# A change to a kernel

A Trainium2 kernel in raw Bass. Each change is traced through the code before it is run; then its result is given, and at the end why.

## The inputs

From the reference program:

~~~python
D_MODEL = 1024
BATCH = 1
SEQ = 512
DEPTH = 1
DEC_BATCH = 8
DEC_SEQ = 8
PAST_LEN = 256
PAGE_SIZE = 128
D_RNN = D_MODEL
LRU_BLOCKS = 16
LRU_BLOCK = D_RNN // LRU_BLOCKS
LRU_CONV = 4
LRU_C = 8.0
ATT_PATTERNS = ((128, 1), (512, 4), (2048, 16))
N_GROUPS = len(ATT_PATTERNS)
HEADS_PER_GROUP = 4
HEAD_DIM = 128
ATT_W = N_GROUPS * HEADS_PER_GROUP * HEAD_DIM
ATT_OUT = HEADS_PER_GROUP * HEAD_DIM
ATT_Q_BLOCK = 128
D_FF = 3 * D_MODEL
FFN_CONV = 3
N_IN = 2 * D_RNN + 3 * ATT_W + 2 * D_MODEL
IN_SPLITS = (D_RNN, 2 * D_RNN, 2 * D_RNN + ATT_W, 2 * D_RNN + 2 * ATT_W,
             2 * D_RNN + 3 * ATT_W, 2 * D_RNN + 3 * ATT_W + D_MODEL)
NORM_EPS = 1e-6
NEG_BIG = -1e30
kernel_name = 'hawk_dilated_swa_convffn_step'
~~~

The reference program's inputs, by name, type and shape:

~~~text
x_prompt: float32 [1, 512, 1024]
x_sample: float32 [8, 8, 1024]
state_lru_h: float32 [1, 8, 1024]
state_lru_conv: float32 [1, 8, 3, 1024]
cache_k_g0: float32 [1, 8, 128, 4, 128]
cache_v_g0: float32 [1, 8, 128, 4, 128]
cache_k_g1: float32 [1, 8, 256, 4, 128]
cache_v_g1: float32 [1, 8, 256, 4, 128]
cache_k_g2: float32 [1, 8, 256, 4, 128]
cache_v_g2: float32 [1, 8, 256, 4, 128]
state_ffn_conv: float32 [1, 8, 2, 6144]
norm1_g: float32 [1, 1024]
w_in: float32 [1, 1024, 8704]
conv_a_w: float32 [1, 4, 1024]
conv_a_b: float32 [1, 1024]
lru_wa: float32 [1, 16, 64, 64]
lru_ba: float32 [1, 1024]
lru_wx: float32 [1, 16, 64, 64]
lru_bx: float32 [1, 1024]
lru_lambda: float32 [1, 1024]
q_norm_g: float32 [1, 3, 128]
k_norm_g: float32 [1, 3, 128]
w_br_a: float32 [1, 1024, 1024]
w_br_b: float32 [1, 512, 1024]
w_out: float32 [1, 1024, 1024]
norm2_g: float32 [1, 1024]
w_up: float32 [1, 1024, 6144]
conv_f_w: float32 [1, 3, 6144]
conv_f_b: float32 [1, 6144]
w_down: float32 [1, 3072, 1024]
~~~

## The kernel

This version passes the check below. Parts that the changes do not touch are left out, as marked.

~~~python
from contextlib import ExitStack
import concourse.bass as bass
from concourse import mybir
F32 = mybir.dt.float32
F32R = mybir.dt.float32r
ALU = mybir.AluOpType
ACT = mybir.ActivationFunctionType
AX_X = mybir.AxisListType.X
P = 128
D = 1024
KT = D // P
SEQ = 512
NB, NT = 8, 8
NS = NB * NT
TOK = SEQ + NS
HALF = TOK // 2
PAST = 256
NG, NH, HD = 3, 4, 128
GW = NG * HD
AW = NG * NH * HD
# ... lines 21 to 23 left out
XA0, GA0, Q0, K0, V0, GTA0, GTB0 = 0, D, 2 * D, 2 * D + AW, 2 * D + 2 * AW, 2 * D + 3 * AW, 3 * D + 3 * AW
# ... lines 25 to 32 left out
STRIP, SLOTS = 32, 2
DIA = SLOTS * P + NT * SLOTS
CLS = (0, P, HALF, HALF + P)
V_CW, V_CB, V_BA, V_BX, V_LAM, V_N1, V_N2, V_SC, V_H0 = 0, 4, 5, 6, 7, 8, 9, 10, 34
V_N = 42
F_W, F_B, F_S, F_N = 0, 3, 4, 20
FPK, SPK = 6, 4
XPAD, XSEQ = 3, 3 + NT
XS0 = XPAD + SEQ
XW = XS0 + NB * XSEQ
LW = XW - XPAD
UPAD, USEQ = 2, 2 + NT
US0 = UPAD + SEQ
UW = US0 + NB * USEQ
CW = UW - UPAD
NRAW, NSPL = 3, 6
NTL = 5
NSLOT = 3 * NTL
U_GA = 9 * NH
U_LRU = U_GA + KT
U_BB = U_LRU + 3 * KT
U_BA = U_BB + KT
U_OUT = U_BA + KT
U_FFN = U_OUT + KT
U_ALL = U_FFN + 2 * FT + 3 * KT
NPAIR, NRND = FT, 3
PPR = NPAIR // NRND
def ring(u):
    return u % NSPL if u < U_GA else (u - U_GA) % 2
def parts(u):
    return u + 1 + 3 + (u >= U_BA)
def rows_tiles(t):
    return (t + 1) - (t + 1) // NTL
def up_unit(i):
    return U_FFN + 2 * i + KT * min((i - 1) // PPR if i else 0, NRND - 1)
def down_unit(r, m):
    pairs = min((r + 1) * PPR + 1, NPAIR)
    return U_FFN + 2 * pairs + KT * r + m
def ffn_steps():
    for i in range(NPAIR):
        yield "up", i, 0
        for r in range(NRND):
            if i == min((r + 1) * PPR, NPAIR - 1):
# ... lines 76 to 83 stand in the diff
    w_br_a = t["w_br_a"][0].rearrange("(k p) n -> p k n", p=P)
    w_br_b = t["w_br_b"][0].rearrange("(k p) n -> p k n", p=P)
    w_out = t["w_out"][0].rearrange("(k p) n -> p k n", p=P)
    w_up = t["w_up"][0].rearrange("(k p) n -> p k n", p=P)
    w_down = t["w_down"][0].rearrange("(k p) n -> p k n", p=P)
    out = t["out"]
    def cols(w, c, k0=0, kn=KT):
        return w[:, k0:k0 + kn, c:c + P]
    units = []
    for hp in range(NH):
        for base in (K0, Q0, V0):
            for g in range(NG):
                units.append(cols(w_in, base + (g * NH + hp) * HD))
    for m in range(KT):
        units.append(cols(w_in, GTA0 + m * P))
    for c in range(KT):
        units += [cols(w_in, XA0 + c * P), cols(w_in, GA0 + c * P), cols(w_in, GTB0 + c * P)]
    for m in range(KT):
        units.append(cols(w_br_b, m * P, 0, NH))
    for m in range(KT):
        units.append(cols(w_br_a, m * P))
    for m in range(KT):
        units.append(cols(w_out, m * P))
    for kind, i, m in ffn_steps():
        if kind == "up":
            assert up_unit(i) == len(units)
            units += [cols(w_up, i * P), cols(w_up, DFF + i * P)]
        else:
            assert down_unit(i, m) == len(units)
            units.append(cols(w_down, m * P, i * PPR, PPR))
    assert len(units) == U_ALL
    nkt = [u.shape[1] for u in units]
    x_rows = t["x_prompt"][0].rearrange("(i r) d -> r i d", r=NCLS)
    x_srows = t["x_sample"].rearrange("b t d -> (b t) d")
    ctx = ExitStack()
    with ctx:
        def sem(name):
            return ctx.enter_context(nc.semaphore(name))
        def at(start, name, shape, dt=F32):
            return nc.alloc_sbuf_tensor_at(name, shape, dt, offset=start)
        KB = 1024
        o_const = 16512
        o_vt = o_const + 1056
# ... lines 127 to 198 left out
        sg_a = at(o_r, "sg_a", [P, KT, TOK])
# ... lines 200 to 243 left out
        ps = [ctx.enter_context(nc.psum_tensor(f"ps{i}", [P, 1024], F32)) for i in range(4)]
        pu = [ps[1], ps[0]]
        acc = [p[:, :].rearrange("p (h n) -> p h n", h=2)[:, :, 0:HALF] for p in pu]
        TQ, SC, TRN = ps[1], ps[2], ps[3]
# ... lines 248 to 264 left out
        sc_ps, sc_read, mx_ready, p_ready, pT_ps, pT_ready = (sem(x) for x in ("sc_ps", "sc_read", "mx_ready", "p_ready", "pT_ps", "pT_ready"))
        o_ps, r_ready, o_ready, at_ps, at_ready = (sem(x) for x in ("o_ps", "r_ready", "o_ready", "at_ps", "at_ready"))
# ... lines 267 to 269 left out
        kcT_ps, kcT_used = sem("kcT_ps"), sem("kcT_used")
        kcT_rdy = [sem("kcT_rdy0"), sem("kcT_rdy1")]
        gw_zero, gw_in = sem("gw_zero"), sem("gw_in")
        l_link, xa_pad, xc_rdy, gate_ps, l_gr, gate_read = (sem(x) for x in ("l_link", "xa_pad", "xc_rdy", "gate_ps", "l_gr", "gate_read"))
        as_rdy, aa_rdy, a2_rdy, m2_rdy, mul_rdy, y_rdy, y_hi_rdy, y_lo_rdy = (sem(x) for x in ("as_rdy", "aa_rdy", "a2_rdy", "m2_rdy", "mul_rdy", "y_rdy", "y_hi_rdy", "y_lo_rdy"))
        lst_rdy, lst_ps, lrow_rdy, l_out = sem("lst_rdy"), sem("lst_ps"), sem("lrow_rdy"), sem("l_out")
        sga_rdy, mg_rdy, mg_hi_rdy, mg_lo_rdy = (sem(x) for x in ("sga_rdy", "mg_rdy", "mg_hi_rdy", "mg_lo_rdy"))
        x2_in, x2_ps, x2_cp, sq2_rdy, sq_added, sq2_hi_rdy, sq2_lo_rdy, sq2_used, x2_pad = (sem(x) for x in (
            "x2_in", "x2_ps", "x2_cp", "sq2_rdy", "sq_added", "sq2_hi_rdy", "sq2_lo_rdy", "sq2_used", "x2_pad"))
        ones_rdy = sem("ones_rdy")
        root2_rdy, rinv2_rdy, xg2_hi, xg2_lo = (sem(x) for x in ("root2_rdy", "rinv2_rdy", "xg2_hi", "xg2_lo"))
        u_pad, f_link, cg_rdy, gl_rdy, cv_rdy, gm_rdy, g_hi_rdy, g_lo_rdy = (sem(x) for x in ("u_pad", "f_link", "cg_rdy", "gl_rdy", "cv_rdy", "gm_rdy", "g_hi_rdy", "g_lo_rdy"))
        fst_rdy, fst_ps, frow_rdy, f_out = sem("fst_rdy"), sem("fst_ps"), sem("frow_rdy"), sem("f_out")
        yt_ps, yt_rdy, y_out = sem("yt_ps"), sem("yt_rdy"), sem("y_out")
        def diag(row):
            slots = row.rearrange("p (s n) -> p s n", n=P + NT)[:, :, 0:P]
            return slots.rearrange("p s (j n) -> p s j n", n=STRIP)[:, :, :, 0:NT]
        def strip(row, s, j):
            return row[:, s * P + j * STRIP:s * P + (j + 1) * STRIP]
        def strips(ap):
            used = ap.rearrange("p (j n) -> p j n", n=STRIP)[:, :, 0:SLOTS * NT]
            return used.rearrange("p j (s t) -> p s j t", t=NT)
        def by_batch(ap):
            return ap.rearrange("p (s j t) -> p s j t", s=SLOTS, t=NT)
        def halves(b):
            return b.rearrange("p (h n) -> p h n", h=2)
        def prompt(b):
            return halves(b)[:, :, 0:2 * P].rearrange("p h (r i) -> p h r i", r=2)
        def sample(b):
            return halves(b)[:, :, 2 * P:HALF].rearrange("p h (b t) -> p h b t", t=NT)
        def acc_prompt(a):
            return a[:, :, 0:2 * P].rearrange("p h (r i) -> p h r i", r=2)
        def acc_sample(a):
            return a[:, :, 2 * P:HALF].rearrange("p h (b t) -> p h b t", t=NT)
        def in_classes(b):
            return b.rearrange("p (i h r) -> p h r i", h=2, r=2)
        def group(b, w):
            return b.rearrange("p (g d) -> p g d", d=w)
        def gbank(tl):
            return ps[0][:, 512 * (tl % 2):512 * (tl % 2) + GW]
        def feature_bank(g):
            return TQ[:, 0:SEQ] if g == 0 else SC[:, 512 * (g - 1):512 * g]
        def sample_features(g):
            return TQ[:, SEQ + g * P:SEQ + g * P + NS]
# ... lines 314 to 320 stand in the diff
            return TRN[:, 512 * (b % 2):512 * (b % 2) + 512]
        def seqs(ap, width):
            return ap.rearrange("p (b n) -> p b n", n=width)
        def done(eng, u):
            if u < U_GA:
                eng.wait_ge(tile_done, NTL * (u // 3 + 1))
            else:
                eng.wait_ge(unit_done, u - U_GA + 1)
        def freed(u):
            return (u - U_GA) // 2
        def taken(eng, u):
            eng.wait_ge(acc_free[u % 2], freed(u) + 1)
        block = ctx.enter_context(nc.Block())
        @block.sync
        def _(sp):
            def load(u):
                if u >= NRAW:
                    sp.wait_ge(lo_ready, parts(u - NRAW))
                if u == U_BA:
                    for k, s in ((slice(0, 4), raw_in[u % NRAW]), (slice(4, KT), raw_late)):
                        sp.dma_start(w_raw[:, u % NRAW, k, :], units[u][:, k, :]).then_inc(s, 16)
                    return
                sp.dma_start(w_raw[:, u % NRAW, 0:nkt[u], :], units[u]).then_inc(raw_in[u % NRAW], 16)
            def load_half(u, q):
                k = slice(4 * q, 4 * q + 4)
                sp.dma_start(w_raw[:, u, k, :], units[u][:, k, :]).then_inc((raw_in, raw_half)[q][u], 16)
            sp.dma_start(x_tok[:, 0, :], x_rows[0]).then_inc(x_in[0], 16)
            sp.dma_start(const[:, :], t["consts"][:, 0:C_PM]).then_inc(s_const, 16)
            for u in range(3):
                load_half(u, 0)
            sp.dma_start(x_tok[:, 1, :], x_rows[1]).then_inc(x_in[1], 16)
            for u in range(3):
                load_half(u, 1)
            for r in range(2, NCLS):
                sp.dma_start(x_tok[:, r, :], x_rows[r]).then_inc(x_in[r], 16)
            sp.dma_start(x_tok[0:NS, NCLS, :], x_srows).then_inc(x_in[NCLS], 16)
            for u in range(3, 6):
                load(u)
            sp.dma_start(masks[:, :], t["consts"][:, C_PM:C_N]).then_inc(s_mask, 16)
            for u in range(6, U_ALL):
                load(u)
            def store_y(m, n0, n1):
                sp.dma_start(out[0][0].rearrange("(n p) d -> p n d", p=P)[:, n0:n1, m * P:(m + 1) * P],
                             y_tok[:, n0:n1, m * P:(m + 1) * P]).then_inc(y_out, 16)
# ... lines 365 to 375 left out
        def _(pool):
# ... lines 377 to 412 left out
            def store(hp, kv, g):
                buf = v_tok if kv else k_tok
                o_p, o_s = out[4 + 2 * g + kv][0, 0], out[13 + 2 * g + kv]
                s = kv_out[2 * g + kv]
# ... lines 417 to 451 left out
            pool.wait_ge(at_ready, 5 * NH)
# ... lines 453 to 490 left out
        def _(pe):
# ... lines 492 to 533 left out
                    for i, (part, x) in enumerate(((0, x_hi), (0, x_lo), (1, x_hi))):
                        for a in range(2):
                            last = mm(pu[u % 2][:, 512 * a:512 * a + HALF], w[:, part, k, :],
                                      x[:, k, HALF * a:HALF * (a + 1)],
                                      start=(k == 0 and i == 0), stop=(k == n - 1 and i == 2))
                last.then_inc(unit_done, 1)
            def x_to_features(r):
                if r >= 2:
                    pe.wait_ge(h_lo_rdy, r)
                bank = TRN if r % 2 else TQ
                rows = NS if r == NCLS else P
                for c in range(KT):
                    if c == 0 or (r == 0 and c == KT // 2):
                        pe.wait_ge(x_norm, r + 2 if r else 1 + 2 * c // KT)
                    last = tr(bank[:, c * rows:(c + 1) * rows], x_tok[0:rows, r, c * P:(c + 1) * P], ident[0:rows, 0:rows])
                    if r == 0 and c == KT // 2 - 1:
                        last.then_inc(xT_ps, 1)
                last.then_inc(xT_ps, 1)
            def warm(n):
                for _ in range(n):
                    mm(TRN[:, 512:512 + GW], sq[:, 0:P], sq[:, :], start=True, stop=True)
            def vector_rows():
                pe.wait_ge(s_nat, 16 * 10)
                for c in range(KT):
                    last = tr(TRN[:, c * V_N:(c + 1) * V_N], nat_v[:, c * P:(c + 1) * P], ident[0:V_N, 0:V_N])
                last.then_inc(vt_ps, 1)
            def ffn_vector_rows(i):
                if i == 0:
                    pe.wait_ge(s_nat_f, 48)
                    pe.wait_ge(vt_ready, 1)
                n = FPK * F_N
                for g in range(4):
                    last = tr(TRN[:, 512 * i + g * n:512 * i + (g + 1) * n], nat_f[:, 4 * i + g, :], ident[0:n, 0:n])
                if i == 1:
                    last.then_inc(vt_ps, 1)
            def to_features(hp, kv, g):
                n = 6 * hp + NG * kv + g
                pe.wait_ge(scaled, n + 1)
                if g == 0:
                    if n:
                        pe.wait_ge(tq_rdy, n)
                        pe.wait_ge(tqs_rdy, 2 * hp + kv)
                    else:
                        pe.wait_ge(s_zero, 1)
# ... lines 578 to 583 stand in the diff
            def cached_keys_T(hp, b):
                n = hp * NB + b
                pe.wait_ge(kc_in[n // 2 % 2], 80 * (n // NKC + 1))
                if b == 0:
                    pe.wait_ge(vt_ready, 2)
                    if hp:
                        pe.wait_ge(at_ready, 5 * hp)
                if n >= 2:
                    pe.wait_ge(kcT_rdy[n % 2], n // 2)
                for i in range(4):
                    last = tr(key_bank(b)[:, i * P:(i + 1) * P], kc[:, n % NKC, i, :], ident)
                last.then_inc(kcT_ps, 1)
            def cached_scores(hp, s):
                n = hp * NB + 4 * s + 3
                for p in range(2):
                    pe.wait_ge(kcT_rdy[p], (n + 1) // 2)
                if s == 0:
                    pe.wait_ge(tq_rdy, 6 * hp + 6)
                    pe.wait_ge(tqs_rdy, 2 * hp + 2)
                for g, c0, cn in ((0, 0, P), (1, P, 2 * P), (2, 3 * P, P)):
                    for j in range(4):
                        last = mm(SC[j * STRIP:(j + 1) * STRIP, c0:c0 + cn], strip(dia[:, g, :], s, j), kcT[:, j, c0:c0 + cn],
                                  start=(s == 0 and g == 0), stop=(s == SLOTS - 1), skip_group_check=True)
                last.then_inc(kcT_used, 4)
                if s == SLOTS - 1:
                    for g in range(NG):
                        last = mm(SC[:, 512 + g * NS:512 + (g + 1) * NS], qb[:, g, :], kT[:, g, SEQ:TOK], start=True, stop=True)
                    last.then_inc(sc_ps, 1)
            def scores(hp, i):
                e, r = hp * 5 + i, i - 1
                pe.wait_ge(sc_read, e)
                if i == 1:
                    pe.wait_ge(tq_rdy, 6 * hp + 6)
                rows = slice(r * P, (r + 1) * P)
                keys = kT[:, 0, 0:SEQ].rearrange("p (c i) -> p c i", c=NCLS)
                for j in range(4):
                    mm(SC[j * STRIP:(j + 1) * STRIP, 0:2 * P].rearrange("p (c i) -> p c i", c=NCLS),
                       qT[:, 0, r * P + j * STRIP:r * P + (j + 1) * STRIP], keys[:, :, window(j):window(j) + NWK],
                       start=True, stop=True)
                mm(SC[:, 2 * P:3 * P], qT[:, 1, rows], kT[:, 1, rows], start=True, stop=True)
                mm(SC[:, 3 * P:4 * P], qT[:, 2, rows], kT[:, 2, rows], start=True, stop=True).then_inc(sc_ps, 1)
            def probs_T(hp, i):
                e = hp * 5 + i
# ... lines 627 to 635 stand in the diff
                    for g in range(NG):
                        last = tr(TRN[0:NS, 512 + g * P:512 + (g + 1) * P], prob[:, 512 + g * NS:512 + (g + 1) * NS], ident)
                last.then_inc(pT_ps, 1)
            def values(hp, i):
# ... lines 640 to 646 stand in the diff
                    srcs = [(probT[:, (1 + g) * P:(2 + g) * P], v_tok[:, r, g, :]) for g in (1, 2)]
                else:
                    pe.wait_ge(g_free, rows_tiles(NSLOT * hp + 13))
                    pe.wait_ge(smp_rdy, 3 * hp + 3)
                    pe.wait_ge(vc_in, 16 * (3 + NB) * (hp + 1))
                    srcs = [(p_new[:, g * P:(g + 1) * P], v_tok[:, NCLS, g, :]) for g in range(NG)]
                for n, (p_, v_) in enumerate(srcs):
                    mm(o_bank(), p_, v_, start=(n == 0), stop=(n == len(srcs) - 1), skip_group_check=True)
                if i:
                    for n in range(2):
                        for j in range(4):
                            last = mm(o_bank()[j * STRIP:(j + 1) * STRIP, :], strip(probT[:, n * P:(n + 1) * P], 0, j),
                                      vs[:, window(j) // STRIP, n, :], start=False, stop=(n == 1), skip_group_check=True)
                else:
                    for s in range(SLOTS):
                        for n in range(4):
                            for j in range(4):
                                last = mm(o_bank()[j * STRIP:(j + 1) * STRIP, :], strip(dia[:, n, :], s, j),
                                          vc[:, 4 * s + j, n, :], start=False, stop=(s == SLOTS - 1 and n == 3),
                                          skip_group_check=True)
                last.then_inc(o_ps, 1)
            def out_T(hp, i):
                e = hp * 5 + i
# ... lines 670 to 677 stand in the diff
                 "A": cached_scores, "B": lambda hp, s: cached_scores(hp - 1, 1), "S": lambda hp, i: scores(hp - 1, i),
                 "P": lambda hp, i: probs_T(hp - 1, i), "V": lambda hp, i: values(hp - 1, i),
                 "O": lambda hp, i: out_T(hp - 1, i), "X": lambda hp, r: x_to_features(r),
                 "N": lambda hp, i: vector_rows(), "F": lambda hp, i: ffn_vector_rows(i)}[step[0]](hp, int(step[1]))
            pe.wait_ge(warm_rdy, 1)
            warm(4)
            pe.wait_ge(s_const, 16)
            pe.wait_ge(s_rows, 48)
            for a in range(2):
                last = mm(SC[:, 512 * a:512 * a + 512], ones[0:1, :], g1_row[0:1, 512 * a:512 * a + 512], start=True, stop=True)
            last.then_inc(row_ps, 1)
            warm(2)
            x_to_features(0)
            mm(gbank(1), ones[0:1, :], gk_row[0:1, :], start=True, stop=True)
            tr(ps[0][:, 512 + GW:512 + GW + NG], nat_q[:, :], ident[0:NG, 0:NG]).then_inc(row_ps, 1)
            warm(1)
            for hp in range(NH):
                for s in range(NSLOT):
                    steps = dict(OWN_PE.get(s, {}))
                    if hp:
                        steps.update(NEXT_PE.get(s, {}))
                    elif s in X_AT:
                        steps[X_AT[s]] = f"X{s + 1}"
                    elif s == 6:
                        steps[2] = "N0"
                    elif s == 8:
                        steps.update({2: "F0", 5: "F1"})
                    row_tile(hp, s, steps, {0: 3, 4: 6} if hp == s == 0 else {})
            def steps_of(names):
                for step in names.split():
                    attend(NH, step)
            for m in range(KT):
                if m == 0:
                    pe.wait_ge(tq_rdy, 6 * NH)
                    pe.wait_ge(tqs_rdy, 2 * NH)
                if m == 1:
                    pe.wait_ge(g_free, rows_tiles(NSLOT * NH - 1))
                    pe.wait_ge(smp_rdy, 3 * NH)
                unit(U_GA + m, h_hi, h_lo, None, {k: (lambda names=names: steps_of(names)) for k, names in NEXT_PE.get(m, {}).items()})
            def gate_products(c):
                if c == 0:
                    pe.wait_ge(gw_in, 64)
                    pe.wait_ge(at_ready, 5 * NH)
# ... lines 721 to 860 left out
        def _(act):
            A = act.activation
            def hi_split(u):
# ... lines 864 to 866 left out
                if NSPL <= u < U_GA:
                    done(act, u - NSPL)
                elif u >= U_GA:
                    done(act, u - 2 if u >= U_GA + 2 else u - NSPL)
# ... lines 871 to 886 left out
            def x_hi(r):
                bank = TRN if r % 2 else TQ
# ... lines 889 to 964 left out
            def take_probs_T(hp, i):
# ... lines 966 to 969 left out
                if i:
                    A(probT[:, :], TRN[:, 0:4 * P], ACT.Copy).then_inc(pT_ready, 1)
                else:
                    act.wait_ge(smp_rdy, 3 * hp + 3)
                    for n in range(4):
                        A(diag(dia[:, n, :]), strips(TRN[:, n * P:(n + 1) * P]), ACT.Copy)
                    A(p_new[0:NS, :], TRN[0:NS, 512:512 + GW], ACT.Copy).then_inc(pT_ready, 1)
            def take_out(hp, i):
                e = hp * 5 + i
                act.wait_ge(at_ps, e + 1)
                if i:
                    A(att[:, hp, CLS[i - 1]:CLS[i - 1] + P], oT_bank(), ACT.Copy).then_inc(at_ready, 1)
                else:
                    A(sample(att[:, hp, :]), strips(oT_bank()), ACT.Copy).then_inc(at_ready, 1)
            def split_ahead(hp, s):
                if 1 <= s % NTL <= 3:
                    u = 3 * (3 * hp + s // NTL + 1) + s % NTL - 1
                    if u < U_GA + 2:
                        hi_split(u)
            act.dma_start(g1_row[:, :], t["norm1_g"]).then_inc(s_rows, 16)
            act.dma_start(gk_row[:, :], t["k_norm_g"].rearrange("o g d -> o (g d)")).then_inc(s_rows, 16)
            act.dma_start(nat_q[:, :], t["q_norm_g"][0]).then_inc(s_rows, 16)
            act.preload_act_table_set("sqrt_and_others")
            act.wait_ge(s_const, 16)
            x_stat(0)
            for u in range(3):
                hi_half(u, 0)
            x_hi(0)
            x_stat(1)
            for u in range(3):
                hi_half(u, 1)
            x_hi(1)
            x_stat(2)
            for hp in range(NH):
                for s in range(NSLOT):
                    tl = NSLOT * hp + s
                    prev = hp and s < 6
                    if hp == 0 and 1 <= s <= 2:
                        x_stat(s + 2)
                    if hp == 0 and 1 <= s <= 3:
                        x_hi(s + 1)
                    if hp == 0 and s == 4:
                        act.preload_act_table_set("natural_log_exp_and_others")
                    if tl:
# ... lines 1014 to 1023 stand in the diff
                    if s == 7:
                        key_features(hp, 0)
                        key_features(hp, 2)
                    if s == 12:
# ... lines 1028 to 1035 stand in the diff
                    if s in (10, 11):
                        take_cached_T(hp, 2 * s - 19)
                    if hp == 0 and s == 11:
                        softplus()
                    if s == 14:
                        for b in (5, 7):
                            take_cached_T(hp, b)
                    if prev and s < 5:
                        exps(hp - 1, s)
            def gate_raw(u, dst):
                done(act, u)
                A(halves(dst), acc[u % 2], ACT.Copy).then_inc(acc_free[u % 2], 1)
            def gate_tanh(u, dst):
                done(act, u)
                A(halves(dst), acc[u % 2], ACT.Tanh, scale=0.5).then_inc(acc_free[u % 2], 1)
            def att_hi_of(hp):
                A(att_hi[:, hp, :], att[:, hp, :], ACT.Copy).then_inc(at_hi_rdy, 1)
            for m in range(KT):
                if m == 0:
                    take_rows(NSLOT * NH - 1)
                if 1 <= m <= 5:
# ... lines 1057 to 1074 stand in the diff
                if c >= 2:
                    act.wait_ge(lst_rdy, c - 1)
                x = xa[:, c % 2, :]
                for a in range(2):
                    A(in_classes(x[:, XPAD:XS0])[:, a], acc_prompt(acc[u % 2])[:, a], ACT.Copy)
                A(seqs(x[:, XS0:XW], XSEQ)[:, :, XPAD:XSEQ].rearrange("p (h b) t -> p h b t", h=2),
                  acc_sample(acc[u % 2]), ACT.Copy).then_inc(acc_free[u % 2], 1)
            def gates(c):
                act.wait_ge(gate_ps, c + 1)
                if c:
                    act.wait_ge(y_rdy, c)
                def gate(i, dst, to, frm):
                    return A(halves(dst[to, :]), halves(ps[2 + i][frm, :])[:, :, 0:LW // 2], ACT.Tanh,
                             scale=0.5, bias=sp4[frm, 2 + i, c:c + 1])
                gate(0, g_r, slice(0, P), slice(0, P)).then_inc(l_gr, 1)
                gate(1, g_i, slice(0, LB), slice(LB, P))
                gate(1, g_i, slice(LB, P), slice(0, LB)).then_inc(gate_read, 1)
                act.wait_ge(l_gr, c + 1)
                A(a_a[:, :], g_r[:, :], ACT.Exp, scale=sp4[:, 1, c:c + 1], bias=sp4[:, 1, c:c + 1]).then_inc(aa_rdy, 1)
                A(a_s[:, :], g_r[:, :], ACT.Tanh, scale=sp4[:, 0, c:c + 1], bias=sp4[:, 0, c:c + 1]).then_inc(as_rdy, 1)
            def root(c):
                act.wait_ge(m2_rdy, c + 1)
                A(a_s[:, :], a_s[:, :], ACT.Sqrt).then_inc(mul_rdy, 1)
            def y_part(c):
                act.wait_ge(y_rdy, c + 1)
                A(y_hi[:, c, :], l_y[:, :], ACT.Copy).then_inc(y_hi_rdy, 1)
            act.wait_ge(at_lo_rdy, NH)
            for c in range(KT):
                u = U_LRU + 3 * c
                hi_split(u + 1)
                if c:
                    gate_tanh(u - 1, sg_b[:, c - 1, :])
                    root(c - 1)
                else:
                    gate_raw(U_LRU - 1, sg_a[:, KT - 1, :])
                hi_split(u + 2)
                xa_rows(c)
                if c:
                    y_part(c - 1)
                hi_split(u + 3)
                done(act, u + 1)
                if c >= 2:
                    act.wait_ge(y_rdy, c - 1)
                A(halves(ga[:, c % 2, :]), acc[(u + 1) % 2], ACT.Gelu_apprx_tanh).then_inc(acc_free[(u + 1) % 2], 1)
# ... lines 1119 to 1126 left out
            for m in range(KT):
                u = U_BA + m
                hi_split(u + 1)
                taken(act, U_GA + m)
                A(sg_a[:, m, :], sg_a[:, m, :], ACT.Sigmoid).then_inc(sga_rdy, 1)
# ... lines 1132 to 1199 left out
        def _(dve):
            STT, TT, TS = dve.scalar_tensor_tensor, dve.tensor_tensor, dve.tensor_scalar
            def lo_split(u):
                if u >= U_ALL:
                    return
                if u == U_BA:
                    for q in range(2):
                        k = slice(4 * q, 4 * q + 4)
                        dve.wait_ge(hi_ready, parts(u) - 1 + q)
                        TT(w_s[:, ring(u), 1, k, :], w_raw[:, u % NRAW, k, :], w_s[:, ring(u), 0, k, :],
                           ALU.subtract).then_inc(lo_ready, 1)
                    return
                dve.wait_ge(hi_ready, parts(u))
                TT(w_s[:, ring(u), 1, 0:nkt[u], :], w_raw[:, u % NRAW, 0:nkt[u], :],
                   w_s[:, ring(u), 0, 0:nkt[u], :], ALU.subtract).then_inc(lo_ready, 1)
# ... lines 1215 to 1218 left out
            def x_scale(r):
# ... lines 1220 to 1225 left out
                for c in (slice(0, D // 2), slice(D // 2, D)) if r == 0 else (slice(0, D),):
                    STT(x_tok[0:rows, r, c], x_tok[0:rows, r, c], xst[0:rows, 2, r:r + 1], SC[0:rows, c],
                        ALU.mult, ALU.mult).then_inc(x_norm, 1)
            def x_lo(r):
                bank = TRN if r % 2 else TQ
# ... lines 1231 to 1309 left out
            def middle_features(hp, kv):
                dve.wait_ge(tq_ps, 6 * hp + NG * kv + 2)
                if kv:
# ... lines 1313 to 1324 left out
            def mask_max(hp, i):
                e, r = hp * 5 + i, i - 1
                dve.wait_ge(sc_ps, e + 1)
                if e == 0:
                    dve.wait_ge(s_mask, 16)
                else:
                    dve.wait_ge(pT_ps, e)
                if e >= 4:
                    dve.wait_ge(o_ready, e - 3)
                st = stat[:, e % 4, :]
                if i:
                    n0, n1, m0, m1 = 2 * P, 2 * P, C_PM + (3 - r) * NWK, C_PM + 7 * NWK
                else:
                    n0, n1, m0, m1 = 4 * P, NG * NS, C_SM, C_SM + 4 * P
                for w, (s0, n, m) in enumerate(((0, n0, m0), (n0, n1, m1))):
                    last = dve.tensor_tensor_reduce(prob[:, s0:s0 + n], SC[:, s0:s0 + n],
                                                    masks[:, m - C_PM:m - C_PM + n], SCALE, -3e38, ALU.add, ALU.max,
                                                    st[:, w:w + 1])
                last.then_inc(sc_read, 1)
                dve.wait_ge(sc_read, e + 1)
                dve.tensor_reduce(st[:, 2:3], st[:, 0:2], AX_X, ALU.max, negate=True).then_inc(mx_ready, 1)
            def normed(hp, i):
                e = hp * 5 + i
                st = stat[:, e % 4, :]
                dve.wait_ge(p_ready, e + 1)
                dve.reciprocal(st[:, 4:5], st[:, 3:4]).then_inc(r_ready, 1)
                dve.wait_ge(r_ready, e + 1)
                dve.wait_ge(o_ps, e + 1)
                if e >= 2:
                    dve.wait_ge(at_ps, e - 1)
                TS(o_sb[:, e % 2, :], o_bank(), st[:, 4:5], None, ALU.mult).then_inc(o_ready, 1)
            def split_ahead(hp, s):
                if 1 <= s % NTL <= 3:
                    u = 3 * (3 * hp + s // NTL + 1) + s % NTL - 1
                    if u < U_GA + 2:
                        lo_split(u)
            dve.memset(sq[:, :], 1.0).then_inc(warm_rdy, 1)
            dve.memset(nrm[:, 0, :], 1.0)
            x_scale(0)
            for u in range(3):
                lo_half(u, 0)
            x_lo(0)
            x_scale(1)
            for u in range(3):
                lo_half(u, 1)
            gain_rows()
            x_lo(1)
            x_scale(2)
# ... lines 1373 to 1379 stand in the diff
                        x_lo(s + 1)
                    if s == 0 and hp:
                        sample_rows(hp - 1, 2)
                    if hp == 0 and s == 10:
                        dve.wait_ge(vt_ps, 2)
                        for a in range(2):
                            last = dve.tensor_copy(ft[:, :, :].rearrange("p (i g) r -> p g i r", i=FPK)[:, 4 * a:4 * a + 4],
                                                   TRN[:, 512 * a:512 * a + FT * F_N].rearrange("p (g r i) -> p g i r", i=FPK, r=F_N))
                        last.then_inc(vt_ready, 1)
                    if s in (5, 10):
                        sample_rows(hp, B - 1)
                        row_sums(hp, B - 1, NCLS)
                        sharpen(hp, B - 1)
                        if not prev:
# ... lines 1394 to 1407 stand in the diff
                        dve.wait_ge(vt_ps, 1)
                        dve.tensor_copy(vt[:, :, :], TRN[:, 0:KT * V_N].rearrange("p (c n) -> p c n", c=KT)).then_inc(vt_ready, 1)
                    if hp == 0 and s == 11:
                        softplus()
                    if s == 12:
                        middle_features(hp, 1)
                    if s == 11:
                        take_cached_T(hp, 2)
                    if s == 14:
                        for b in (4, 6):
                            take_cached_T(hp, b)
# ... lines 1419 to 1434 stand in the diff
            def linked(ins):
                ins.then_inc(l_link, 1)
                link[0] += 1
                dve.wait_ge(l_link, link[0])
            dve.wait_ge(gw_zero, 1)
            def conv(c):
                u = U_LRU + 3 * c
                x, y, v = xa[:, c % 2, :], xc[:, c % 2, :], vt[:, c, :]
                if c >= 2:
                    dve.wait_ge(lst_rdy, c - 1)
                dve.tensor_copy(seqs(x[:, XS0:XW], XSEQ)[:, :, 0:XPAD], seqs(v[:, V_SC:V_H0], 3)).then_inc(xa_pad, 1)
                dve.wait_ge(xa_pad, c + 1)
                taken(dve, u)
                linked(TS(y[:, :], x[:, 0:LW], v[:, V_CW:V_CW + 1], v[:, V_CB:V_CB + 1], ALU.mult, ALU.add))
                for i in (1, 2, 3):
                    ins = STT(y[:, :], x[:, i:i + LW], v[:, V_CW + i:V_CW + i + 1], y[:, :], ALU.mult, ALU.add)
                    if i < 3:
                        linked(ins)
                    else:
                        ins.then_inc(xc_rdy, 1)
            pads = lambda b: seqs(b[:, SEQ:LW], XSEQ)[:, :, XPAD - 1]
            def multiplier(c):
                dve.wait_ge(gate_read, c + 1)
                linked(STT(g_i[:, :], g_i[:, :], 1.0, xc[:, c % 2, :], ALU.add, ALU.mult))
                dve.wait_ge(as_rdy, c + 1)
                dve.wait_ge(a2_rdy, c + 1)
                STT(a_s[:, :], a_2[:, :], 1.0, a_s[:, :], ALU.add, ALU.mult).then_inc(m2_rdy, 1)
            def recur(c, before_scan=lambda: None, after_scan=lambda: None):
                dve.memset(pads(a_a[:, :]), 0.0)
                dve.wait_ge(mul_rdy, c + 1)
                linked(dve.memset(a_s[:, 0:1], 1.0))
                linked(STT(l_u[:, :], g_i[:, :], 0.5, a_s[:, :], ALU.mult, ALU.mult))
                linked(dve.tensor_copy(pads(l_u[:, :]), vt[:, c, V_H0:V_N]))
                before_scan()
                if c:
                    dve.wait_ge(lst_rdy, c)
                    dve.wait_ge(y_lo_rdy, c)
                linked(dve.tensor_tensor_scan(l_h[:, :], a_a[:, :], l_u[:, :], 0.0, ALU.mult, ALU.add))
                after_scan()
                g_ = ga[:, c % 2, :]
                taken(dve, U_LRU + 3 * c + 1)
                TT(prompt(l_y[:, :]), in_classes(l_h[:, 0:SEQ]), prompt(g_), ALU.mult)
                hs_ = seqs(l_h[:, SEQ:LW], XSEQ)[:, :, XPAD:XSEQ]
# ... lines 1478 to 1486 left out
            for c in range(KT):
                u = U_LRU + 3 * c
                lo_split(u + 1)
                if c:
                    recur(c - 1)
                lo_split(u + 2)
# ... lines 1493 to 1495 left out
                lo_split(u + 3)
# ... lines 1497 to 1502 left out
            def branch_a(m):
# ... lines 1504 to 1506 left out
                TT(halves(sg_a[:, m, :]), acc[u % 2], halves(sg_a[:, m, :]), ALU.mult).then_inc(acc_free[u % 2], 1)
                taken(dve, u)
                taken(dve, U_BB + m)
                STT(sg_b[:, m, :], sg_b[:, m, :], 0.5, sg_a[:, m, :], ALU.mult, ALU.add).then_inc(mg_rdy, 1)
# ... lines 1511 to 1513 left out
            lo_split(U_BB + 1)
            recur(KT - 1, lambda: (lo_split(U_BB + 2), branch_b(0)), lambda: (lo_split(U_BB + 3), branch_b(1)))
            y_rest(KT - 1)
            for m in range(3, KT - 1):
                lo_split(U_BB + m + 1)
                branch_b(m - 1)
            branch_b(KT - 2)
            lo_split(U_BA)
            dve.wait_ge(lst_rdy, KT)
            dve.wait_ge(y_lo_rdy, KT)
            for m in range(KT):
                lo_split(U_BA + m + 1)
# ... lines 1526 to 1530 left out
            lo_split(U_OUT + 1)
# ... lines 1532 to 1534 left out
            for c in range(KT):
                u = U_OUT + c
                dve.wait_ge(unit_done, u - U_GA + 1)
# ... lines 1538 to 1547 left out
                lo_split(u + 2)
# ... lines 1549 to 1558 left out
            def ffn_conv(i, j):
# ... lines 1560 to 1570 left out
                lo_split(u + 2)
# ... lines 1572 to 1597 left out
            for kind, i, m in ffn_steps():
# ... lines 1599 to 1602 left out
                else:
                    u = down_unit(i, m)
                    lo_split(u + 2)
# ... lines 1606 to 1660 left out
~~~

## The check

Each version is built for the chip and then run in the instruction-level simulator with its race detector on. The run must end, and the outputs must be finite and agree with the reference within bounds. A version can fail by a data race, a semaphore race, a deadlock, NaN or inf, wrong values, a read of memory that it has not written, or a refusal by the build. The simulator fills memory that was never written with NaN and refuses most reads of bytes that still belong to an earlier tile.

## Change 1, to the kernel above

~~~diff
--- before.py
+++ after.py
@@ -76,8 +76,8 @@
                 for m in range(KT):
                     yield "down", r, m
 OWN_PE = {7: {1: "K0 K1 K2"}, 10: {3: "T0 T1"}, 11: {3: "T2 T3"}, 12: {1: "Q0 Q1 Q2"}, 13: {3: "T4 T5"}, 14: {0: "A0", 4: "T6 T7"}}
-NEXT_PE = {0: {1: "B0"}, 1: {0: "P0 S1", 4: "V0"}, 2: {0: "P1 S2 O0", 4: "V1"}, 3: {0: "P2 S3 O1", 4: "V2"},
-           4: {0: "P3 S4 O2", 4: "V3"}, 5: {0: "P4", 2: "O3", 4: "V4"}, 6: {0: "O4"}}
+NEXT_PE = {0: {1: "B0"}, 1: {1: "P0 S1"}, 2: {1: "P1 V0 S2"}, 3: {1: "P2 O0 V1 S3"}, 4: {1: "P3 O1 V2 S4"},
+           5: {1: "P4 O2 V3"}, 6: {1: "O3 V4"}, 7: {0: "O4"}}
 X_AT = {0: 4, 1: 4, 2: 2, 3: 2}
 def build(nc, t):
     w_in = t["w_in"][0].rearrange("(k p) n -> p k n", p=P)
@@ -314,7 +314,7 @@
         def o_bank():
             return TRN[:, 6 * P:7 * P]
         def oT_bank():
-            return TRN[:, 7 * P:8 * P]
+            return SC[:, 4 * P:5 * P]
         def window(j):
             return STRIP * max(j - 1, 0)
         def key_bank(b):
@@ -578,6 +578,8 @@
                     if hp and not kv:
                         pe.wait_ge(sc_read, 5 * hp)
                 buf = q_tok if kv else k_tok
+                if hp and not kv and g == 2:
+                    pe.wait_ge(at_ready, 5 * hp)
                 for r in range(NCLS):
                     tr(feature_bank(g)[:, r * P:(r + 1) * P], buf[:, r, g, :], ident)
                 tr(TQ[:, SEQ + g * P:SEQ + (g + 1) * P], buf[:, NCLS, g, :], ident).then_inc(tq_ps, 1)
@@ -627,9 +629,8 @@
                 pe.wait_ge(p_ready, e + 1)
                 if e:
                     pe.wait_ge(pT_ready, e)
-                    pe.wait_ge(o_ready, e)
-                if e >= 2:
-                    pe.wait_ge(at_ready, e - 1)
+                    if i == 0:
+                        pe.wait_ge(o_ready, e)
                 for n in range(4):
                     last = tr(TRN[:, n * P:(n + 1) * P], prob[:, n * P:(n + 1) * P], ident)
                 if i == 0:
@@ -640,7 +641,7 @@
                 e, r = hp * 5 + i, i - 1
                 pe.wait_ge(pT_ready, e + 1)
                 if e:
-                    pe.wait_ge(at_ready, e)
+                    pe.wait_ge(o_ready, e)
                 if i:
                     if i == 1:
                         pe.wait_ge(vs_in, 16 * 6 * (hp + 1))
@@ -670,8 +671,6 @@
                 pe.wait_ge(o_ready, e + 1)
                 if e:
                     pe.wait_ge(at_ready, e)
-                if i < 4:
-                    pe.wait_ge(pT_ready, e + 2)
                 tr(oT_bank(), o_sb[:, e % 2, :], ident).then_inc(at_ps, 1)
             def attend(hp, step):
                 {"K": lambda hp, g: to_features(hp, 0, g), "Q": lambda hp, g: to_features(hp, 1, g), "T": cached_keys_T,
@@ -1014,10 +1013,8 @@
                         take_rows(tl - 1)
                     if prev and s:
                         take_probs_T(hp - 1, s - 1)
-                    if hp and s == 6:
-                        take_out(hp - 1, 4)
-                    if prev and s == 5:
-                        take_out(hp - 1, 3)
+                    if hp and 5 <= s <= 7:
+                        take_out(hp - 1, s - 3)
                     if s in (5, 10):
                         sample_stat(hp, s // 10)
                         root_of(hp, s // 10)
@@ -1028,8 +1025,8 @@
                         query_features(hp, 0)
                         query_features(hp, 2)
                         query_strips(hp)
-                    if prev and 2 <= s < 5:
-                        take_out(hp - 1, s - 2)
+                    if hp and 3 <= s < 5:
+                        take_out(hp - 1, s - 3)
                     split_ahead(hp, s)
                     if s == 10:
                         take_cached_T(hp, 0)
@@ -1057,18 +1054,21 @@
                     take_probs_T(NH - 1, m - 1)
                 if m:
                     hi_split(U_GA + m + 1)
-                if 2 <= m <= 6:
-                    take_out(NH - 1, m - 2)
+                if 3 <= m <= 7:
+                    take_out(NH - 1, m - 3)
+                if m:
+                    gate_raw(U_GA + m - 1, sg_a[:, m - 1, :])
                 if m < 5:
                     exps(NH - 1, m)
-                if m:
-                    gate_raw(U_GA + m - 1, sg_a[:, m - 1, :])
                 if m == 6:
-                    act.wait_ge(at_ready, 5 * NH)
+                    act.wait_ge(at_ready, 5 * (NH - 1))
                     for s in kv_out:
                         act.wait_ge(s, 32 * NH)
-                    for hp in range(NH):
+                    for hp in range(NH - 1):
                         att_hi_of(hp)
+                if m == 7:
+                    act.wait_ge(at_ready, 5 * NH)
+                    att_hi_of(NH - 1)
             def xa_rows(c):
                 u = U_LRU + 3 * c
                 done(act, u)
@@ -1373,7 +1373,7 @@
             for hp in range(NH):
                 for s in range(NSLOT):
                     B, r = divmod(s, NTL)
-                    prev = hp and s < 6
+                    prev = hp and s < 7
                     if hp == 0 and 1 <= s <= 2:
                         x_scale(s + 2)
                     if hp == 0 and 1 <= s <= 3:
@@ -1394,14 +1394,14 @@
                             scale_rows(hp, B - 1)
                     elif s and r and s < 10:
                         row_sums(hp, B, r - 1)
-                    if prev and s < 5:
-                        mask_max(hp - 1, s)
                     if s == 7:
                         middle_features(hp, 0)
                         sample_keys(hp)
                     split_ahead(hp, s)
-                    if prev and s:
-                        normed(hp - 1, s - 1)
+                    if prev and s < 5:
+                        mask_max(hp - 1, s)
+                    if prev and s >= 2:
+                        normed(hp - 1, s - 2)
                     if s == 5 and prev:
                         scale_rows(hp, 0)
                     if hp == 0 and s == 6:
@@ -1419,16 +1419,17 @@
             for m in range(KT):
                 if m == 0:
                     sample_rows(NH - 1, 2)
+                if m:
+                    lo_split(U_GA + m + 1)
                 if m < 5:
                     mask_max(NH - 1, m)
-                if m:
-                    lo_split(U_GA + m + 1)
-                if 1 <= m <= 5:
-                    normed(NH - 1, m - 1)
+                if 2 <= m <= 6:
+                    normed(NH - 1, m - 2)
                 if m == 6:
                     for s in kv_out:
                         dve.wait_ge(s, 32 * NH)
-                    for hp in range(NH):
+                if m >= 6:
+                    for hp in range(NH - 1) if m == 6 else (NH - 1,):
                         dve.wait_ge(at_hi_rdy, hp + 1)
                         TT(att_lo[:, hp, :], att[:, hp, :], att_hi[:, hp, :], ALU.subtract).then_inc(at_lo_rdy, 1)
             link = [0]
~~~

### Trace

1. The hunks in order.
- NEXT_PE: moves P, V, O and S of the previous head. P(i) now precedes V(i-1), and a slot 7 holds O4.
- `oT_bank`: from TRN columns 896:1024 to SC columns 512:640, the second bank of ps[2].
- `to_features`: K2 gains a wait on `at_ready`.
- `probs_T`: `o_ready` is kept only for i == 0, and `at_ready` is dropped.
- `values`: `at_ready` e becomes `o_ready` e.
- `out_T`: the `pT_ready` e+2 wait is dropped.
- ACT row loop: `take_out(s-3)` for s = 3..7.
- ACT tail: `take_out(m-3)` for m = 3..7, `gate_raw` before `exps`, `att_hi` for heads 0..2 at m = 6 and head 3 at m = 7.
- DVE row loop: `prev` reaches s = 6, `mask_max` after `split_ahead`, `normed(s-2)`.
- DVE tail: the same shift, `att_lo` split over m = 6 and 7.

2. PE order for a head with e0 = 5*hp. Slot 0: B0. Slot 1: P0 S1. Slot 2: P1 V0 S2. Slot 3: P2 O0 V1 S3. Slot 4: P3 O1 V2 S4. Slot 5: P4 O2 V3. Slot 6: O3 V4. Slot 7: O4 at k=0, then K0 K1 K2 at k=1. The `update` of OWN_PE[7] adds key 0 and keeps key 1, so no step is lost. Each of P0..P4, V0..V4, O0..O4 and S1..S4 appears once.

3. Does the new oT bank meet other users of SC's second bank? `scores` writes columns 0:512 only. The users of 512:1024 are the sample scores in B0 (512:704), `feature_bank(2)`, `mask_max(0)` and the later gate products.
- O0 waits `o_ready` e+1. That follows `normed(0)`, which waits `p_ready`, which comes of the maxima after `sc_read`; the DVE read is over.
- K2 of the next head waits `at_ready` 5*hp, so all five ACT reads are over. Q2 and B0 follow K2 on PE.
- Gate products wait `at_ready` 5*NH.
- S(i) writing bank 0 beside ACT reading bank 1 is two banks, which the Trainium skill's PSUM page allows.
Between O steps, `at_ready` e guards the single oT tile. The bank closes.

4. TRN. P(i>0) writes columns 0:512, bank 0; its reader is ACT's `take_probs_T`, and `pT_ready` e covers the previous one. DVE's `o_bank()` read sits in bank 1 (768:896), so dropping `o_ready` is harmless for i > 0. For i = 0 the transposes reach 512:896 and cover `o_bank`; `o_ready` e is kept there. V(e) writes bank 1: `o_ready` e shows the previous DVE read over, and `pT_ready` e+1 shows ACT's read of 512:896 over. The cached key transposes write both banks after `at_ready` 5*hp, which follows every `o_ready`. P0's write over key banks follows B0, whose `kcT_rdy` waits reach 4*(hp+1) on both parities.

5. Accumulation bits: O's transpose clears bits in SC bank 1 only. A0/B0's open group is in bank 0, and no O step lies between A0 in slot 14 and B0 in slot 0. V's chain in TRN bank 1 starts with `start=(n == 0)`, and nothing comes between its matmuls. It closes.

6. probT is one buffer. V1 reads it, and P2 now comes before V1, so `pT_ps` no longer shows V1 done. Can `take_probs_T(2)` overwrite it? Its head (966 to 969) is left out: four lines before `if i:`. Its `pT_ps` wait must be there; whether an `o_ps` wait is also there is not visible. If it waits `o_ps` e, then the write of probT(2) needs V1, and the step is safe. The printed lines show no fault, but they do not close it either.

7. If that `o_ps` wait exists, is there a cycle? Slot 3: ACT needs P2 and V1. P2 needs `exps(2)` (ACT slot 2) and `pT_ready` of P1 (ACT slot 2). O0 needs `normed(0)` in DVE slot 2. V1 needs `pT_ready` of P1 and `o_ready` of `normed(0)`. All lie one slot earlier. First trip, V0 in slot 2: `take_probs_T(0)` ran in ACT slot 1. Last, slot 6: O3 needs `normed(3)` from DVE slot 5 and `take_out(2)` from ACT slot 5; V4 needs `take_probs_T(4)` from ACT slot 5. No cycle.

8. DVE: `mask_max(s)` now follows `lo_split`, which waits for ACT's `hi_split(s)`, itself after `take_out(s-3)`. At s = 3 that needs O0, which needs only `normed(0)` in DVE slot 2. At s = 5, `sharpen` precedes `normed(3)` and may need ACT slot 5, whose `take_out(2)` needs O2 and thus `normed(2)` in DVE slot 4. S(s) needs `mask_max(s-1)`. These close.

9. Slot 7: ACT `take_out(4)` precedes `key_features(hp, 0)`. It needs O4, which PE issues before K0; O4 needs `normed(4)`, DVE slot 6, admitted by `prev = hp and s < 7`. K2's new wait is for 5*hp, met by that `take_out`. No cycle.

10. stat is e % 4. `mask_max(e)` waits `o_ready` e-3. In slot s DVE has already finished `normed(s-3)`, so the count is e-2. It is met. o_sb is e % 2: `normed(e)` waits `at_ps` e-1, and for e = 2 in slot 4 that is O0 in slot 3.

11. Tail. m = 7: O4 needs `normed(4)` at m = 6; `hi_split` waits for unit m-1 and comes before `take_out`. DVE at m = 6 waits `at_hi_rdy` 1 to 3, given at ACT m = 6; at m = 7 it waits for 4, given after `at_ready` 20. Each ACT iteration needs only PE unit m and DVE iteration m-1 or earlier. PE unit m gets its low weights at DVE m-1 or earlier. `gate_raw` before `exps` waits for unit m-1 only. `at_lo_rdy` still totals NH.

12. Do `att_hi` or `att_lo` share storage with something still read? The `kv_out` waits suggest they lie over the token buffers that Pool stores. ACT at m = 6 has seen O3 but not V4, since PE runs "O3 V4". V4 reads `v_tok[:, 3, 1..2, :]`, `vs` and `probT`. Heads 0..2 of `att_hi` take 3*576*4 = 6912 bytes if 4-byte, less than one token buffer of 5*3*128*4 = 7680. Over k_tok or q_tok that is harmless; over v_tok it would race. The offsets (127 to 198) are left out. `att_lo` is safer: DVE passed `normed(4)`, which waits V4's `o_ps`. O4 still reads o_sb, whose place is also unseen.

13. Weighing. Banks, counts and cross-engine order close on every printed line. Two places rest on unseen lines: probT's reuse and the storage under `att_hi` at m = 6. Either would be a data race. No printed line shows one, and the rest of the waits were reshaped consistently with the new order. The riskiest printed access is O's write into SC bank 1, closed by `pe.wait_ge(at_ready, 5 * hp)` in K2 and by `o_ready` e+1 in O0. The forecast is a pass.

Verdict before the run: it passes the check (chance of passing: 69 in 100).

### Result

The version passed the check. It also gave the right result on a Trainium2 chip.

## Why change 1 passed

A near version failed with a data race:

~~~text
PsumBankConflict: PSUM bank conflict (core 0): DVE READ(ps3) and the earlier Activation READ(ps3) both use PSUM bank 7, partitions 0-31, and nothing orders them: the earlier instruction is Activation instruction #107 and engine DVE is only synchronized with Activation instructions through #104.
Prior Instruction I-7606 : ACT Activation wait:S[at_ps]>=2 out=[dt.float32@att_80_set:[[2304, 128], [1, 128]]] in=[dt.float32@ps3_set+896:[[1024, 128], [1, 128]], 0, 1, 0] func=ActivationFunctionType.Copy  update:S[at_ready]++1
[cut]
~~~

From that version to this one:

~~~diff
--- before.py
+++ after.py
@@ -315,5 +315,5 @@
             return TRN[:, 6 * P:7 * P]
         def oT_bank():
-            return TRN[:, 7 * P:8 * P]
+            return SC[:, 4 * P:5 * P]
         def window(j):
             return STRIP * max(j - 1, 0)
@@ -579,4 +579,6 @@
                         pe.wait_ge(sc_read, 5 * hp)
                 buf = q_tok if kv else k_tok
+                if hp and not kv and g == 2:
+                    pe.wait_ge(at_ready, 5 * hp)
                 for r in range(NCLS):
                     tr(feature_bank(g)[:, r * P:(r + 1) * P], buf[:, r, g, :], ident)
~~~

The easiest break is the ACT read of oT beside the DVE read of o in one PSUM bank. `o_bank()` is `TRN[:, 6 * P:7 * P]`. In the near version oT sat at `TRN[:, 7 * P:8 * P]`, the same bank.

The message shows ACT waiting `at_ps>=2` and reading `ps3_set+896`: this is `take_out` for e = 1. The DVE read is not named; it is likely `normed` for e = 2. PE runs `P3 O1 V2 S4`. V2 waits `o_ready` 2 and `pT_ready` 3, and DVE then waits `o_ps` 3. None of these needs `at_ready` 2. The kernel before the change had `pe.wait_ge(at_ready, e)` in `values`, so V2, and the DVE read after it, followed ACT's read.

Here `return SC[:, 4 * P:5 * P]` puts oT in the second bank of ps2. For i > 0 `scores` and `mask_max` use only columns 0:512 of SC. The i = 0 read of 512:704 precedes O0 through `o_ready`. The added `pe.wait_ge(at_ready, 5 * hp)` keeps the next head's K2 out until all of ACT's reads end.

The rule, from the message and the Trainium skill's PSUM page: two engines, even two readers, may not touch one bank and quadrant at once. The near version was not run on a chip.

The trace in hindsight. Steps 3 and 4 decided it, but neither said why oT must leave `o_bank()`'s bank: ACT's and DVE's reads are unordered once V waits only `o_ready`.

Step 3 is false: "The users of 512:1024 are the sample scores in B0 (512:704), `feature_bank(2)`, `mask_max(0)` and the later gate products". The gain-row matmuls also write `SC[:, 512 * a:512 * a + 512]`, and `x_scale` reads it, in head 0 only, before any O.

Step 11's "DVE iteration m-1 or earlier" is likely wrong: `exps(NH - 1, m)` should need `mask_max(NH - 1, m)` of DVE iteration m. No cycle follows: of ACT's iteration m, that `mask_max` needs `hi_split` (for m = 0, `take_rows`), which comes before `exps`, and S(m) (for m = 0, B0), which it also waits for, needs nothing later from ACT.

Steps 6, 7 and 12 rested on left-out lines. The pass settles, for the checker, probT's reuse and the storage under `att_hi`.

To carry over. When a reordering replaces a wait on one PSUM reader by a wait on another, check whether the two readers are on different engines and their tiles share a bank and quadrant; if so, separate banks or quadrants or an ordering is needed, and the new bank's earlier and later users must be ordered too.
